# SSD diagonal term: head-wise hi/lo packed stationary operand, decay exponential with fused bias, and the matching PSUM layout and evacuation

A Trainium2 kernel in Tile, reviewed for correctness before it was run.

## The reference

~~~python
import math
import jax, jax.numpy as jnp
from jax import lax
import numpy as np
D_MODEL = 2048
BATCH = 1
SEQ = 512
DEPTH = 2
N_MIXERS = 2
NORM_EPS = 1e-6
ATT_HEADS = 16
ATT_HEAD_DIM = 128
ATT_WIDTH = ATT_HEADS * ATT_HEAD_DIM
IDX_HEADS = 16
IDX_HEAD_DIM = 64
TOPK_MAX = 256
Q_BLOCK = 128
A_IN = 4 * ATT_WIDTH + IDX_HEADS * IDX_HEAD_DIM + IDX_HEAD_DIM + IDX_HEADS
REL_BUCKETS = 32
REL_MAX_DIST = 128
SSM_EXPAND = 2
SSM_INNER = SSM_EXPAND * D_MODEL
SSM_HEAD_DIM = 64
SSM_HEADS = SSM_INNER // SSM_HEAD_DIM
SSM_GROUPS = 8
SSM_STATE = 128
SSM_CONV = 4
SSM_CHUNK = 128
SSM_CONV_CH = SSM_INNER + 2 * SSM_GROUPS * SSM_STATE
B_IN = SSM_INNER + SSM_CONV_CH + SSM_HEADS
N_A_LAYERS = (DEPTH + N_MIXERS - 1) // N_MIXERS
N_B_LAYERS = DEPTH // N_MIXERS
kernel_name = "hybrid_dsa_ssd_interleaved"
def rmsnorm(x, w):
    xf = x.astype(jnp.float32)
    y = xf * lax.rsqrt(jnp.mean(xf * xf, axis=-1, keepdims=True) + NORM_EPS)
    return (y * w.astype(jnp.float32)).astype(x.dtype)
def rel_bucket(n):
    n = jnp.maximum(n, 0)
    max_exact = REL_BUCKETS // 2
    nf = jnp.maximum(n, 1).astype(jnp.float32)
    large = max_exact + (jnp.log(nf / max_exact) / math.log(REL_MAX_DIST / max_exact)
                         * (REL_BUCKETS - max_exact)).astype(jnp.int32)
    large = jnp.minimum(large, REL_BUCKETS - 1)
    return jnp.where(n < max_exact, n, large)
def dsa_mixer(h, w_in, w_out, rel_bias):
    b, s, _ = h.shape
    proj = h @ w_in
    sizes = [ATT_WIDTH, ATT_WIDTH, ATT_WIDTH, ATT_WIDTH, IDX_HEADS * IDX_HEAD_DIM, IDX_HEAD_DIM, IDX_HEADS]
    offs = list(np.cumsum(sizes)[:-1])
    q, k, v, g, iq, ik, iw = jnp.split(proj, offs, axis=-1)
    q = q.reshape(b, s, ATT_HEADS, ATT_HEAD_DIM)
    k = k.reshape(b, s, ATT_HEADS, ATT_HEAD_DIM)
    v = v.reshape(b, s, ATT_HEADS, ATT_HEAD_DIM)
    iq = iq.reshape(b, s, IDX_HEADS, IDX_HEAD_DIM)
    iw = iw * (IDX_HEADS ** -0.5 * IDX_HEAD_DIM ** -0.5)
    topk = min(TOPK_MAX, s // 4)
    nblk = s // Q_BLOCK
    pos = jnp.arange(s, dtype=jnp.int32)
    scale = ATT_HEAD_DIM ** -0.5
    def blockify(a):
        return jnp.moveaxis(a.reshape(b, nblk, Q_BLOCK, *a.shape[2:]), 1, 0)
    def attend_block(args):
        qb, iqb, iwb, tb = args
        dots = jnp.einsum('bqhd,bsd->bqsh', iqb, ik)
        score = jnp.einsum('bqsh,bqh->bqs', jax.nn.relu(dots), iwb).astype(jnp.float32)
        causal = pos[None, :] <= tb[:, None]
        score = jnp.where(causal[None], score, -jnp.inf)
        _, idx = lax.top_k(score, topk)
        valid = idx <= tb[None, :, None]
        k_sel = jax.vmap(lambda kb, ib: kb[ib])(k, idx)
        v_sel = jax.vmap(lambda vb, ib: vb[ib])(v, idx)
        bias = rel_bias[rel_bucket(tb[None, :, None] - idx)]
        logits = (jnp.einsum('bqhd,bqkhd->bqhk', qb, k_sel).astype(jnp.float32) * scale
                  + jnp.swapaxes(bias, -1, -2).astype(jnp.float32))
        logits = jnp.where(valid[:, :, None, :], logits, -jnp.inf)
        p = jax.nn.softmax(logits, axis=-1).astype(v.dtype)
        return jnp.einsum('bqhk,bqkhd->bqhd', p, v_sel)
    out = lax.map(attend_block, (blockify(q), blockify(iq), blockify(iw), pos.reshape(nblk, Q_BLOCK)))
    out = jnp.moveaxis(out, 0, 1).reshape(b, s, ATT_WIDTH)
    return (out * jax.nn.silu(g)) @ w_out
def segsum(a):
    t = a.shape[-1]
    cs = jnp.cumsum(a, axis=-1)
    diff = cs[..., :, None] - cs[..., None, :]
    mask = jnp.tril(jnp.ones((t, t), dtype=bool))
    return jnp.where(mask, diff, -jnp.inf)
def ssd_scan(xdt, adt, bm, cm):
    b, s, nh, p = xdt.shape
    ng, n = bm.shape[-2:]
    r = nh // ng
    c, l = s // SSM_CHUNK, SSM_CHUNK
    x_ = xdt.reshape(b, c, l, ng, r, p)
    a_ = adt.reshape(b, c, l, ng, r).transpose(0, 3, 4, 1, 2)
    b_ = bm.reshape(b, c, l, ng, n).astype(jnp.float32)
    c_ = cm.reshape(b, c, l, ng, n).astype(jnp.float32)
    a_cs = jnp.cumsum(a_, axis=-1)
    lmat = jnp.exp(segsum(a_))
    cb = jnp.einsum('bclgn,bcsgn->bgcls', c_, b_)
    y_diag = jnp.einsum('bgcls,bgrcls,bcsgrp->bclgrp', cb, lmat, x_)
    decay_states = jnp.exp(a_cs[..., -1:] - a_cs)
    states = jnp.einsum('bclgn,bgrcl,bclgrp->bcgrpn', b_, decay_states, x_)
    chunk_decay = jnp.exp(a_cs[..., -1])
    def step(carry, inp):
        st, dec = inp
        return carry * dec[..., None, None] + st, carry
    init = jnp.zeros((b, ng, r, p, n), jnp.float32)
    _, prev = lax.scan(step, init, (jnp.moveaxis(states, 1, 0), jnp.moveaxis(chunk_decay, 3, 0)))
    prev = jnp.moveaxis(prev, 0, 1)
    y_off = jnp.einsum('bclgn,bcgrpn,bgrcl->bclgrp', c_, prev, jnp.exp(a_cs))
    return (y_diag + y_off).reshape(b, s, nh, p)
def ssd_mixer(h, w_in, conv_w, conv_b, dt_bias, a_log, d_skip, norm_w, w_out):
    b, s, _ = h.shape
    proj = h @ w_in
    z = proj[..., :SSM_INNER]
    xbc = proj[..., SSM_INNER:SSM_INNER + SSM_CONV_CH]
    dt = proj[..., SSM_INNER + SSM_CONV_CH:]
    xbc = lax.conv_general_dilated(xbc, conv_w[:, None, :].astype(xbc.dtype), window_strides=(1,),
                                   padding=[(SSM_CONV - 1, 0)], dimension_numbers=('NWC', 'WIO', 'NWC'),
                                   feature_group_count=SSM_CONV_CH) + conv_b
    xbc = jax.nn.silu(xbc)
    xs = xbc[..., :SSM_INNER].reshape(b, s, SSM_HEADS, SSM_HEAD_DIM)
    gn = SSM_GROUPS * SSM_STATE
    bm = xbc[..., SSM_INNER:SSM_INNER + gn].reshape(b, s, SSM_GROUPS, SSM_STATE)
    cm = xbc[..., SSM_INNER + gn:].reshape(b, s, SSM_GROUPS, SSM_STATE)
    dt = jax.nn.softplus((dt + dt_bias).astype(jnp.float32))
    a = -jnp.exp(a_log.astype(jnp.float32))
    xf = xs.astype(jnp.float32)
    y = ssd_scan(xf * dt[..., None], dt * a, bm, cm)
    y = y + xf * d_skip.astype(jnp.float32)[:, None]
    y = y.reshape(b, s, SSM_INNER).astype(h.dtype)
    y = rmsnorm(y * jax.nn.silu(z), norm_w)
    return y @ w_out
def setup_inputs(seed: int = 0) -> dict:
    key = jax.random.key(seed)
    ks = jax.random.split(key, 16)
    f32 = jnp.float32
    x = jax.random.normal(ks[0], (BATCH, SEQ, D_MODEL), f32)
    norm_w = 1.0 + 0.02 * jax.random.normal(ks[1], (DEPTH, D_MODEL), f32)
    a_w_in = jax.random.normal(ks[2], (N_A_LAYERS, D_MODEL, A_IN), f32) * D_MODEL ** -0.5
    a_w_out = jax.random.normal(ks[3], (N_A_LAYERS, ATT_WIDTH, D_MODEL), f32) * ATT_WIDTH ** -0.5
    rel_bias = 0.5 * jax.random.normal(ks[4], (REL_BUCKETS, ATT_HEADS), f32)
    b_w_in = jax.random.normal(ks[5], (N_B_LAYERS, D_MODEL, B_IN), f32) * D_MODEL ** -0.5
    b_conv_w = jax.random.normal(ks[6], (N_B_LAYERS, SSM_CONV, SSM_CONV_CH), f32) * SSM_CONV ** -0.5
    b_conv_b = 0.01 * jax.random.normal(ks[7], (N_B_LAYERS, SSM_CONV_CH), f32)
    dt0 = jnp.exp(jax.random.uniform(ks[8], (N_B_LAYERS, SSM_HEADS), f32,
                                     math.log(1e-3), math.log(1e-1)))
    b_dt_bias = dt0 + jnp.log(-jnp.expm1(-dt0))
    b_a_log = jnp.log(jax.random.uniform(ks[9], (N_B_LAYERS, SSM_HEADS), f32, 1.0, 16.0))
    b_d = 1.0 + 0.1 * jax.random.normal(ks[10], (N_B_LAYERS, SSM_HEADS), f32)
    b_norm_w = 1.0 + 0.02 * jax.random.normal(ks[11], (N_B_LAYERS, SSM_INNER), f32)
    b_w_out = jax.random.normal(ks[12], (N_B_LAYERS, SSM_INNER, D_MODEL), f32) * SSM_INNER ** -0.5
    final_norm_w = 1.0 + 0.02 * jax.random.normal(ks[13], (D_MODEL,), f32)
    return {"x": x, "norm_w": norm_w, "a_w_in": a_w_in, "a_w_out": a_w_out, "rel_bias": rel_bias,
            "b_w_in": b_w_in, "b_conv_w": b_conv_w, "b_conv_b": b_conv_b, "b_dt_bias": b_dt_bias,
            "b_a_log": b_a_log, "b_d": b_d, "b_norm_w": b_norm_w, "b_w_out": b_w_out,
            "final_norm_w": final_norm_w}
def reference(x, norm_w, a_w_in, a_w_out, rel_bias, b_w_in, b_conv_w, b_conv_b, b_dt_bias,
              b_a_log, b_d, b_norm_w, b_w_out, final_norm_w):
    for i in range(DEPTH):
        h = rmsnorm(x, norm_w[i])
        j = i // N_MIXERS
        if i % N_MIXERS == 0:
            x = x + dsa_mixer(h, a_w_in[j], a_w_out[j], rel_bias)
        else:
            x = x + ssd_mixer(h, b_w_in[j], b_conv_w[j], b_conv_b[j], b_dt_bias[j], b_a_log[j],
                              b_d[j], b_norm_w[j], b_w_out[j])
    return rmsnorm(x, final_norm_w)
_drawn_inputs = setup_inputs
def setup_inputs(seed=0):
    import zlib
    import numpy as np
    out = dict(_drawn_inputs(seed))
    spreads = {}
    factors = {'b_conv_b': 5.589, 'b_norm_w': 4.043, 'final_norm_w': 2.774}
    for name, (base, spread) in spreads.items():
        noise = np.random.default_rng([zlib.crc32(name.encode()), seed]).standard_normal(out[name].shape)
        drawn = base * np.exp(spread * noise) if base else spread * noise
        out[name] = __import__('jax').numpy.asarray(drawn.astype(out[name].dtype))
    for name, factor in factors.items():
        out[name] = (out[name] * factor).astype(out[name].dtype)
    return out
~~~

## The kernel before

This version passed the check below.

Parts that the change does not touch are left out, as marked.

~~~python
import math
from contextlib import ExitStack
import numpy as np
import concourse.bass as bass
import concourse.tile as tile
from concourse import mybir
from concourse._compat import with_exitstack
F32 = mybir.dt.float32
F32R = mybir.dt.float32r
AF = mybir.ActivationFunctionType
ALU = mybir.AluOpType
AX = mybir.AxisListType.X
P = 128
S = 512
D = 2048
KD = D // P
NB = S // P
HA = 16
HI = 64
TOPK = 128
EPS = 1e-6
INNER = 4096
KI = INNER // P
HB = 64
G = 8
STATE = 128
LEAD = 3
HOP = 2
WARM = 12
NEG = -1e30
FILL = -1e37
GONE = -3e38
C_NW0, C_NW1, C_FW, C_BNW, C_CW, C_CB, C_D = 0, 16, 32, 48, 80, 272, 320
NCOLS = 352
# ... lines 35 to 51 left out
):
    nc = tc.nc
    ve, sc, te, gp, sy = nc.vector, nc.scalar, nc.tensor, nc.gpsimd, nc.sync
    const = ctx.enter_context(tc.tile_pool(name="const", bufs=1))
    raw_pool = ctx.enter_context(tc.tile_pool(name="raw", bufs=3))
    slots = ctx.enter_context(tc.tile_pool(name="slots", bufs=86))
    small = ctx.enter_context(tc.tile_pool(name="small", bufs=24))
    banks = ctx.enter_context(tc.tile_pool(name="banks", bufs=8, space=bass.MemoryType.PSUM))
    dram = ctx.enter_context(tc.tile_pool(name="dram", bufs=1, space=bass.MemoryType.DRAM))
    ctx.enter_context(tc.manual_schedule())
    def T(name, dt=F32):
        return slots.tile([P, S], dt, tag="u", name=name)
    def SM(name, n=4):
        return small.tile([P, 4], F32, tag="sm", name=name)[:, :n]
    def PS(name):
        return banks.tile([P, S], F32, tag="s", name=name)
    def f(ap):
        return ap.bitcast(F32)
    def mul(out, a, b):
        ve.tensor_tensor(out=out, in0=a, in1=b, op=ALU.mult)
    def add(out, a, b):
        ve.tensor_tensor(out=out, in0=a, in1=b, op=ALU.add)
    def sub(out, a, b):
        ve.tensor_tensor(out=out, in0=a, in1=b, op=ALU.subtract)
    def split(hi, lo, src):
        sc.copy(out=hi, in_=src)
        yield HOP
        sub(lo, src, f(hi))
    def split_scaled(name, src, col):
        hi, lo = T(name + "h", F32R), T(name + "l", F32R)
        sc.activation(out=hi, in_=src, func=AF.Copy, scale=col)
# ... lines 83 to 85 left out
    ones = const.tile([P, P], F32, name="ones")
# ... lines 87 to 90 left out
    cols = const.tile([P, NCOLS], F32, name="cols")
    heads = const.tile([HB, 2], F32, name="heads")
    sy.dma_start(out=cols, in_=cols_in)
    ve.tensor_scalar(out=cols[:, C_CW:C_D], in0=cols[:, C_CW:C_D], scalar1=0.5, scalar2=None, op0=ALU.mult)
    def col(base, k):
        return cols[:, base + k : base + k + 1]
    ident = const.tile([P, P], F32, name="ident")
    tri = const.tile([P, P], F32, name="tri")
    cmax = const.tile([P, P], F32, name="cmax")
    m0 = const.tile([P, P], F32, name="m0")
# ... lines 101 to 110 left out
    rbc = const.tile([P, S], F32, name="rbc")
    rcol = const.tile([P, 4], F32, name="rcol")
    qscale = const.tile([P, 4], F32, name="qscale")
    iwc = const.tile([P, NB, HA], F32, name="iwc")
    dt_tok = const.tile([P, NB, HB], F32, name="dt_tok")
    naloc = const.tile([P, NB, HB], F32, name="naloc")
    dtd = const.tile([P, 2, HB], F32, name="dtd")
    negA = const.tile([HB, 1], F32, name="negA")
# ... lines 119 to 134 left out
    class Dense:
# ... lines 136 to 143 left out
        def load(self, c, eng=sy):
            r = raw_pool.tile([P, 16 * P], F32, tag="raw", name="raw")
# ... lines 146 to 169 left out
        def mm(self, u, kk):
# ... lines 171 to 180 left out
            if self.packed:
                te.matmul(out[: 2 * m], w[2], xh[:, ts], start=first, stop=last, skip_group_check=True)
                te.matmul(out[:m], w[0], xl[:, ts], start=False, stop=last, skip_group_check=True)
            else:
                te.matmul(out[:m], w[0], xh[:, ts], start=first, stop=False)
                te.matmul(out[:m], w[0], xl[:, ts], start=False, stop=False)
                te.matmul(out[:m], w[1], xh[:, ts], start=False, stop=last)
            if kk == 3 and u not in self.keep:
                del held[u]
            if last:
                run(self.evac(out if self.packed else out[:m]))
    class TokenMajor:
        given, early = None, None
# ... lines 194 to 196 left out
        def load(self, c, eng=sy):
            r = raw_pool.tile([P, 16 * P], F32, tag="raw", name="raw")
# ... lines 199 to 201 left out
        def split_hi(self, u):
            self.w[u] = [T("wh", F32R), T("wl", F32R)]
            sc.copy(out=self.w[u][0], in_=self.raw[u])
        def split_lo(self, u):
            sub(self.w[u][1], self.raw.pop(u), f(self.w[u][0]))
        def mm(self, u, b):
            if u == 0 and b == 0:
                self.acc = [PS("acc") for _ in range(NB)]
            wh, wl = self.w[u]
            xh, xl = self.operand(u)
            bs, out = slice(b * P, (b + 1) * P), self.acc[b]
            te.matmul(out, xh[:, bs], wh, start=u == 0, stop=False)
            te.matmul(out, xh[:, bs], wl, start=False, stop=False)
            te.matmul(out, xl[:, bs], wh, start=False, stop=u == 15)
            if b == NB - 1:
                del self.w[u]
# ... lines 218 to 231 left out
    def rms_chain(acc, count, want_cols, done):
        ss = PS("ss")
        for b in range(NB):
            te.matmul(ss[:, b : b + 1], acc[:, b * P : (b + 1) * P], ones[:, 0:1], start=True, stop=True)
        r = yield from rsqrt_cols(ss[:, :4], count)
        yield 4
        bc = PS("bc")
        for b in range(NB):
            te.matmul(bc[:, b * P : (b + 1) * P], r[:, b : b + 1].to_broadcast([P, P]), ident,
                      start=True, stop=True)
        ve.tensor_copy(out=rbc, in_=bc)
        if want_cols:
            ve.tensor_copy(out=rcol, in_=r)
        if done:
            done()
    def rsqrt_cols(ss, count):
        n = ss.shape[1]
        v, r, t = SM("v", n), SM("r", n), SM("t", n)
        ve.tensor_scalar(out=v, in0=ss, scalar1=1.0 / count, scalar2=EPS, op0=ALU.mult, op1=ALU.add)
        sc.activation(out=t, in_=v, func=AF.Sqrt)
        yield HOP
        ve.reciprocal(out=r, in_=t)
        mul(t, v, r)
        mul(t, t, r)
        ve.tensor_scalar(out=t, in0=t, scalar1=-0.5, scalar2=1.5, op0=ALU.mult, op1=ALU.add)
        mul(r, r, t)
        return r
    class SquareSum:
        def __init__(self):
            self.acc = None
        def push(self, x):
            q = T("sq")
            sc.activation(out=q, in_=x, func=AF.Square)
            yield HOP
            if self.acc is None:
                self.acc = q
            else:
                add(self.acc, self.acc, q)
    xf, xhl = {}, {}
    def load_x(k, eng):
        xf[k] = T("x")
        eng.dma_start(out=xf[k], in_=xT[k])
    def prep_x(k):
        xhl[k] = yield from split_scaled("x", xf[k], col(C_NW0, k))
    opA = lambda k: xhl[k]
    sum0 = SquareSum()
    def square_x():
        for k in range(KD):
            yield from sum0.push(xf.pop(k))
            yield 1
        yield 4
# ... lines 283 to 285 left out
    bias_scr = dram.tile([HA, P * 385], F32, name="bias_scr")
    def bias_setup():
# ... lines 288 to 290 left out
        yield 16
        r = PS("r")
        te.matmul(r[:HA, :384], rel[:32, :HA], oh[:32, :384], start=True, stop=True)
        rs, c0 = T("rs"), SM("c0", 1)
        ve.tensor_copy(out=c0[:HA], in_=r[:HA, 0:1])
        ve.tensor_scalar(out=rs[:HA, :384], in0=r[:HA, :384], scalar1=c0[:HA], scalar2=None, op0=ALU.subtract)
        dst = bias_scr.rearrange("h (p m) -> h p m", m=385)[:, :, 0:384]
        sy.dma_start(out=dst, in_=rs[:HA, None, :384].to_broadcast([HA, P, 384]))
    def bias_load(h):
        b = T("bias")
        src = bias_scr[h : h + 1, 127 : 127 + P * 384]
        src = src.rearrange("o (p m) -> (o p) m", m=384)[:, 0:256]
# ... lines 303 to 308 left out
    def evac_iq(t):
        def go(ps):
            a, b = T("iqa", F32R), T("iqb", F32R)
            for q, h, l in ((a, slice(0, HI), slice(HI, P)), (b, slice(HI, P), slice(0, HI))):
                sc.copy(out=q[h, :384], in_=ps[h])
                yield HOP
                sub(q[l, :384], ps[h], f(q[h, :384]))
            iqhl[t] = (a, b)
        return go
    def evac_idx(ps):
        ik, iw = T("ik"), T("iw")
        mul(ik[:HI], ps[:HI], rbc[:HI])
        mul(iw[HI : HI + HA], ps[HI : HI + HA], rbc[HI : HI + HA])
        hi, lo = T("ikh", F32R), T("ikl", F32R)
        yield 1
        yield from split(hi[:HI], lo[:HI], ik[:HI])
        sy.dma_start(out=f(hi[HI:]), in_=f(hi[:HI]))
        sy.dma_start(out=f(lo[HI:]), in_=f(lo[:HI]))
        ikhl.extend([hi, lo])
        spawn(index_thread(iw), 14)
    def index_thread(iw):
        pt = PS("iwt")
        for b in range(NB):
            te.transpose(pt[:, b * HA : (b + 1) * HA], iw[HI : HI + HA, b * P : (b + 1) * P],
                         ident[HI : HI + HA, HI : HI + HA])
        ve.tensor_tensor(out=iwc, in0=pt[:, : NB * HA].rearrange("p (b h) -> p b h", h=HA),
                         in1=rcol[:, :, None].to_broadcast([P, NB, HA]), op=ALU.mult)
        ve.tensor_scalar(out=iwc, in0=iwc, scalar1=(HA * HI) ** -0.5, scalar2=None, op0=ALU.mult)
        yield 1
        hi, lo = ikhl
        for i in range(1, NB):
# ... lines 340 to 342 left out
            for h in range(HA):
                q = iqhl[h // 2][h % 2]
                r = slice((h % 2) * HI, (h % 2 + 1) * HI)
                qs = slice((i - 1) * P, i * P)
                ps = PS("dots")
                te.matmul(ps[:, :w], q[:, qs], hi[:, :w], start=True, stop=False)
                te.matmul(ps[:, :w], q[r, qs], lo[r, :w], start=False, stop=True)
                rl = T("relu")
                yield 1
                sc.activation(out=rl[:, :w], in_=ps[:, :w], func=AF.Relu)
                yield HOP
                if h == 0:
                    ve.tensor_scalar(out=s[:, :w], in0=rl[:, :w], scalar1=iwc[:, i, h : h + 1], scalar2=None,
                                     op0=ALU.mult)
                else:
                    ve.scalar_tensor_tensor(out=s[:, :w], in0=rl[:, :w], scalar=iwc[:, i, h : h + 1],
                                            in1=s[:, :w], op0=ALU.mult, op1=ALU.add)
            dg = s[:, i * P : w]
            ve.tensor_tensor(out=dg, in0=dg, in1=cmax, op=ALU.min)
            spawn(topk_thread(i, w))
        iqhl.clear()
        ikhl.clear()
    def topk_thread(i, w):
        s = score.pop(i)
        for r in range(TOPK // 8):
            m8 = small.tile([P, 8], F32, tag="m8", name="m8")
# ... lines 369 to 375 left out
    def silu_from(ps, out):
        zr, t = T("zr"), T("th")
        ve.scalar_tensor_tensor(out=zr, in0=ps, scalar=0.5, in1=rbc, op0=ALU.mult, op1=ALU.mult)
        yield 1
        sc.activation(out=t, in_=zr, func=AF.Tanh)
        yield HOP
        ve.scalar_tensor_tensor(out=out, in0=t, scalar=1.0, in1=zr, op0=ALU.add, op1=ALU.mult)
    def evac_g(h):
        def go(ps):
            s = T("silug")
            yield from silu_from(ps, s)
            if h in o_wait:
                o = o_wait.pop(h)
                mul(o, o, s)
                og[h] = o
            else:
                silu_g[h] = s
        return go
    def evac_q(h):
        def go(ps):
            hi, lo = T("qh", F32R), T("ql", F32R)
            bias_t[h] = bias_load(h)
            yield from split(hi, lo, ps)
            qhl[h] = (hi, lo)
        return go
    def evac_k(h):
        def go(ps):
            kf, hi, lo = T("kf"), T("kh", F32R), T("kl", F32R)
            mul(kf, ps, rbc)
            yield 1
            yield from split(hi, lo, kf)
            khl[h] = (hi, lo)
            spawn(head_thread(h), 3)
        return go
    def evac_v(grp):
        def go(ps, b):
            hi, lo = T("vh", F32R), T("vl", F32R)
            vhl[grp, b] = (hi, lo)
            sc.activation(out=hi, in_=ps, func=AF.Copy, scale=rcol[:, b : b + 1])
            yield HOP
            ve.scalar_tensor_tensor(out=lo, in0=ps, scalar=rcol[:, b : b + 1], in1=f(hi), op0=ALU.mult,
                                    op1=ALU.subtract)
        return go
    def head_thread(h):
        qh, ql = qhl.pop(h)
        kh, kl = khl.pop(h)
        bias = bias_t.pop(h)
        la, lb, lc = T("la"), T("lb"), T("lc")
        prob = {3: la, 0: lb[:, :P], 2: lb[:, P:], 1: lc[:, : 2 * P]}
        for grp in ((3,), (2, 0), (1,)):
            ps = PS("sps")
            for i in grp:
                w = (i + 1) * P
                o = ps[:, P:] if i == 2 else ps[:, :w]
                qs = slice(i * P, w)
                te.matmul(o, qh[:, qs], kh[:, :w], start=True, stop=False)
                te.matmul(o, qh[:, qs], kl[:, :w], start=False, stop=False)
                te.matmul(o, ql[:, qs], kh[:, :w], start=False, stop=True)
            yield 2
            for i in grp:
                w = (i + 1) * P
                o = ps[:, P:] if i == 2 else ps[:, :w]
                l = prob[i]
                nm, sm = SM("nm", 1), SM("sm", 1)
                ve.scalar_tensor_tensor(out=l[:, :w], in0=o, scalar=qscale[:, i : i + 1],
                                        in1=(sel[i][:, :w] if i else m0), op0=ALU.mult, op1=ALU.add)
                if i:
                    add(l[:, w - 2 * P : w], l[:, w - 2 * P : w], bias)
                else:
                    add(l[:, :P], l[:, :P], bias[:, P:])
                yield 1
                ve.tensor_reduce(out=nm, in_=l[:, :w], op=ALU.max, axis=AX, negate=True)
                yield 1
                sc.activation(out=l[:, :w], in_=l[:, :w], func=AF.Exp, bias=nm, accum_out=sm)
                yield HOP
                ve.reciprocal(out=sm, in_=sm)
                ve.tensor_scalar(out=l[:, :w], in0=l[:, :w], scalar1=sm, scalar2=None, op0=ALU.mult)
# ... lines 453 to 455 left out
        for grp in ((0,), (1, 3), (2,)):
            ps = PS("ptp")
            n = 0
            hi, lo = T("pth", F32R), T("ptl", F32R)
# ... lines 460 to 466 left out
            yield 2
            yield from split(hi[:, :n], lo[:, :n], ps[:, :n])
            yield 1
        yield 3
        o = PS("av")
        for j in range(NB):
            hs = slice((h % 4) * P, (h % 4 + 1) * P)
            vh, vl = vhl[h // 4, j]
            ph, pl = pt[j]
            te.matmul(o[:, j * P :], vh[:, hs], ph, start=j == 0, stop=False, skip_group_check=True)
            te.matmul(o[:, j * P :], vh[:, hs], pl, start=False, stop=False, skip_group_check=True)
            te.matmul(o[:, j * P :], vl[:, hs], ph, start=False, stop=j == NB - 1, skip_group_check=True)
            if h % 4 == 3:
                del vhl[h // 4, j]
        res = T("og")
        yield 2
        if h in silu_g:
            mul(res, o, silu_g.pop(h))
            og[h] = res
        else:
            sc.copy(out=res, in_=o)
            o_wait[h] = res
    def og_convert_thread():
        for h in range(HA):
            while h not in og:
                yield 1
            x = og.pop(h)
            hi, lo = T("ogh", F32R), T("ogl", F32R)
            yield from split(hi, lo, x)
            oghl[h] = (hi, lo)
        sel.clear()
    x1_scr = dram.tile([KD, P, S], F32, name="x1_scr")
# ... lines 499 to 503 left out
    def evac_oa(j):
        def go(ps):
            x1 = xres.pop(j)
            add(x1, x1, ps)
            sy.dma_start(out=x1_scr[j], in_=x1)
            if j + 2 < KD:
                res_load(xT, j + 2)
            if j < KD - 1:
                yield 1
            x1hl[j] = yield from split_scaled("x1", x1, col(C_NW1, j))
            yield from sum1.push(x1)
            if j == KD - 1:
# ... lines 516 to 518 left out
    r_scr = dram.tile([HB, 768], F32, name="r_scr")
    dt_ready = [False]
    def evac_dt(ps):
        H = slice(0, HB)
        v, v2 = T("dtv")[H], T("dtl")[H]
        sc.copy(out=v2, in_=ps[HB:])
        yield HOP
        add(v, v2, ps[H])
        mul(v, v, rbc[H])
        yield 2
        ve.tensor_scalar(out=v, in0=v, scalar1=heads[:, 0:1], scalar2=None, op0=ALU.add)
        a, u, z, w, pz = T("a")[H], T("uu")[H], T("z")[H], T("w")[H], T("pz")[H]
        yield 1
        sc.activation(out=a, in_=v, func=AF.Abs)
        yield 1
        sc.activation(out=u, in_=a, func=AF.Exp, scale=-1.0)
        yield HOP
        ve.tensor_scalar(out=z, in0=u, scalar1=2.0, scalar2=None, op0=ALU.add)
        for c in range(2 * NB):
            yield 2
            ve.reciprocal(out=w[:, c * 64 : (c + 1) * 64], in_=z[:, c * 64 : (c + 1) * 64])
        yield 2
        mul(z, u, w)
        mul(w, z, z)
        yield 2
        ve.tensor_scalar(out=pz, in0=w, scalar1=1.0 / 15, scalar2=1.0 / 13, op0=ALU.mult, op1=ALU.add)
        for c in (11, 9, 7, 5, 3, 1):
            mul(pz, pz, w)
            ve.tensor_scalar(out=pz, in0=pz, scalar1=1.0 / c, scalar2=None, op0=ALU.add)
            yield 3
        mul(pz, pz, z)
        ve.tensor_scalar(out=v, in0=v, scalar1=0.0, scalar2=None, op0=ALU.max)
        yield 3
        dt = T("dt")[H]
        ve.scalar_tensor_tensor(out=dt, in0=pz, scalar=2.0, in1=v, op0=ALU.mult, op1=ALU.add)
        sc.activation(out=negA, in_=heads[:, 1:2], func=AF.Exp)
        yield HOP
        ve.tensor_scalar(out=negA, in0=negA, scalar1=-1.0, scalar2=None, op0=ALU.mult)
        ad, one = a, u
# ... lines 558 to 561 left out
        for c in range(NB):
            t = T("scan")[H]
            n = S - c * P
            ve.tensor_tensor_scan(out=t[:, :n], data0=one[:, :n], data1=ad[:, c * P :], initial=0.0,
                                  op0=ALU.mult, op1=ALU.add)
            scans.append(t)
            yield 2
# ... lines 569 to 571 left out
        yield 8
        pt = PS("dtp")
        for c in range(NB):
            te.transpose(pt[:, c * HB : (c + 1) * HB], dt[:, c * P : (c + 1) * P], ident[H, H])
            te.transpose(pt[:, 256 + c * HB : 256 + (c + 1) * HB], scans[c][:, :P], ident[H, H])
        yield 2
        ve.tensor_copy(out=dt_tok, in_=pt[:, :256].rearrange("p (c h) -> p c h", h=HB))
        ve.tensor_scalar(out=naloc, in0=pt[:, 256:].rearrange("p (c h) -> p c h", h=HB), scalar1=-1.0, scalar2=None,
                         op0=ALU.mult)
        end = PS("end")
        for c, last in ((0, 2 * P - 1), (1, P - 1)):
            te.matmul(end[:, c * HB : (c + 1) * HB], scans[c][:, last : last + 1].to_broadcast([HB, P]), ident[H, H],
                      start=True, stop=True)
        yield 2
        ve.tensor_tensor(out=dtd, in0=end[:, : 2 * HB].rearrange("p (c h) -> p c h", h=HB), in1=naloc[:, :2], op=ALU.add)
        yield 1
        sc.activation(out=dtd, in_=dtd, func=AF.Exp)
        yield HOP
        ve.tensor_tensor(out=dtd, in0=dtd, in1=dt_tok[:, :2], op=ALU.mult)
        dt_ready[0] = True
    opB = lambda k: x1hl[k]
    bhl, chl, cbt, state_in, xs, xdt, yoff, decay, bcl = {}, {}, {}, {}, {}, {}, {}, {}, {}
    zs, yy, yg, yghl = {}, {}, {}, {}
    def conv_silu(ps, ct, out):
        rw, hh = T("rw"), T("hh")
        mul(rw, ps, rbc)
        yield 1
        sc.activation(out=hh, in_=rw, func=AF.Identity, scale=col(C_CW, 4 * ct + 3), bias=col(C_CB, ct))
        yield HOP
        for d in (1, 2, 3):
            ve.scalar_tensor_tensor(out=hh[:, d:], in0=rw[:, : S - d], scalar=col(C_CW, 4 * ct + 3 - d),
                                    in1=hh[:, d:], op0=ALU.mult, op1=ALU.add)
            yield 1
        t = rw
        sc.activation(out=t, in_=hh, func=AF.Tanh)
        yield HOP
        ve.scalar_tensor_tensor(out=out, in0=t, scalar=1.0, in1=hh, op0=ALU.add, op1=ALU.mult)
    def evac_bc(g, which):
        def go(ps):
            v = T("bcv")
            yield from conv_silu(ps, (KI if which is bhl else KI + G) + g, v)
            hi, lo = T("bch", F32R), T("bcl", F32R)
            yield 1
            yield from split(hi, lo, v)
            which[g] = (hi, lo, v)
            if which is chl:
                spawn(cb_thread(g), 11)
        return go
    def cb_thread(g):
        bh, bl, bv = bhl.pop(g)
        ch, cl, _ = chl.pop(g)
        cba, cbb = T("cba"), T("cbb")
        pa, pb = PS("cpa"), PS("cpb")
        for s, pp in ((0, pa[:, :256]), (2, pa[:, 256:]), (1, pb[:, :P]), (3, pb[:, P:256])):
            ss = slice(s * P, (s + 1) * P)
            ls = slice(s * P, (s // 2 + 1) * 256)
            te.matmul(pp, bh[:, ss], ch[:, ls], start=True, stop=False)
            te.matmul(pp, bh[:, ss], cl[:, ls], start=False, stop=False)
            te.matmul(pp, bl[:, ss], ch[:, ls], start=False, stop=True)
            if s == 2:
                yield 1
        for s in range(2):
            te.transpose(pb[:, 256 + s * P : 256 + (s + 1) * P], bv[:, s * P : (s + 1) * P], ident)
        yield 2
        cut = lambda a: a.rearrange("p (e l) -> p e l", l=P)
        tri2 = tri[:, None, :].to_broadcast([P, 2, P])
        ve.tensor_tensor(out=cut(cba)[:, 0:4:2], in0=cut(pa)[:, 0:4:2], in1=tri2, op=ALU.mult)
        sc.copy(out=cut(cba)[:, 1:4:2], in_=cut(pa)[:, 1:4:2])
        yield 1
        ve.tensor_tensor(out=cut(cbb)[:, :2], in0=cut(pb)[:, :2], in1=tri2, op=ALU.mult)
        bth, btl = T("bth", F32R)[:, :256], T("btl", F32R)[:, :256]
        yield from split(bth, btl, pb[:, 256:])
        cbt[g] = [cba[:, :256], cba[:, 256:], cbb[:, :256]]
        state_in[g] = (bth, btl, ch, cl)
    def evac_x(p):
        def go(ps):
            v = T("xs")
            yield from conv_silu(ps, p, v)
            xs[p] = v
        return go
    def evac_z(p):
        def go(ps):
            v = T("zs")
            yield from silu_from(ps, v)
            zs[p] = v
            yield from try_yg(p)
        return go
    yg_scr = dram.tile([KI, P, S], F32, name="yg_scr")
    sum2 = SquareSum()
    SPILL = 24
    def try_yg(p):
        if p in zs and p in yy:
            y = yy.pop(p)
            mul(y, y, zs.pop(p))
            if p < SPILL:
                sy.dma_start(out=yg_scr[p], in_=y)
                yg[p] = None
            else:
                yg[p] = y
            yield 1
            yield from sum2.push(y)
    def bc_load(p):
        ts = []
        for m in range(3):
            t = T("bc")
            src = r_scr[2 * p : 2 * p + 2, 256 * m : 256 * (m + 1)]
            sy.dma_start(out=t.rearrange("p (e l) -> p e l", e=2), in_=src[None].to_broadcast([P, 2, 256]))
            ts.append(t)
        bcl[p] = ts
    heads2 = lambda a: a.rearrange("p (c e d) -> p c e d", e=2, d=64)
    def xdt_make(p, d2):
        ps = PS("xst")
        for c in range(NB):
            te.transpose(ps[:, c * P : (c + 1) * P], xs[p][:, c * P : (c + 1) * P], ident)
        v, hi, lo = T("xdt"), T("xdh", F32R), T("xdl", F32R)
        hs = slice(2 * p, 2 * p + 2)
        yield 2
        ve.tensor_tensor(out=heads2(v), in0=heads2(ps), in1=dt_tok[:, :, hs, None].to_broadcast([P, NB, 2, 64]),
                         op=ALU.mult)
        ve.tensor_tensor(out=heads2(d2), in0=heads2(ps[:, :256]),
                         in1=dtd[:, :, hs, None].to_broadcast([P, 2, 2, 64]), op=ALU.mult)
        yield 1
        yield from split(hi, lo, v)
        xdt[p] = (hi, lo)
    def pairs_thread(p):
        bth, btl, ch, cl = state_in[p // 4]
        d2 = T("xd2")
        for e in range(2):
            yield from xdt_make(p + e, d2[:, 256 * e : 256 * e + 256])
        hi, lo = T("xd2h", F32R), T("xd2l", F32R)
        yield from split(hi, lo, d2)
        yield 8
        st = PS("st")[:, :256]
        blk = lambda a, s: a.rearrange("p (e c d) -> p c e d", e=2, c=2)[:, s]
        for s in range(2):
            ss = slice(s * P, (s + 1) * P)
            te.matmul(st, bth[:, ss], blk(hi, s), start=s == 0, stop=False)
            te.matmul(st, bth[:, ss], blk(lo, s), start=False, stop=False)
            te.matmul(st, btl[:, ss], blk(hi, s), start=False, stop=s == 1)
        sh, sl = T("sth", F32R)[:, :256], T("stl", F32R)[:, :256]
        yield 2
        yield from split(sh, sl, st)
        yield 5
        yo = PS("yo")
        for e in range(2):
            o, es = yo[:, 256 * e : 256 * e + 256], slice(e * P, (e + 1) * P)
            te.matmul(o, sh[:, es], ch[:, 256:], start=True, stop=False)
            te.matmul(o, sh[:, es], cl[:, 256:], start=False, stop=False)
            te.matmul(o, sl[:, es], ch[:, 256:], start=False, stop=True)
        t = T("yo")
        yield 2
        sc.copy(out=t, in_=yo)
        for e in range(2):
            yoff[p + e] = t[:, 256 * e : 256 * e + 256]
    BLOCK = (0, 2, None)
    def m_make(p, m):
        t = bcl[p][m]
        t3 = t.rearrange("p (e l) -> p e l", e=2)
        cb = cbt[p // 4][m]
        if m == 1:
            ex = T("ex")[:, :256]
            for e in range(2):
                r = slice(64 * e, 64 * e + 64)
                sc.activation(out=ex[r], in_=t3[r, e], func=AF.Exp)
            decay[p] = ex
            yield 1
        for e in range(2):
            parts = ((0, 256, BLOCK[m]),) if m < 2 else ((0, P, 1), (P, 256, 3))
            for a, b, s in parts:
                ve.tensor_scalar(out=t3[:, e, a:b], in0=t3[:, e, a:b], scalar1=naloc[:, s, 2 * p + e : 2 * p + e + 1],
                                 scalar2=0.0, op0=ALU.add, op1=ALU.min)
        yield 1
        sc.activation(out=t, in_=t, func=AF.Exp)
        yield HOP
        ve.tensor_tensor(out=t3, in0=t3, in1=cb[:, None, :].to_broadcast([P, 2, 256]), op=ALU.mult)
        hi, lo = T("mh", F32R), T("ml", F32R)
        yield 1
        yield from split(hi, lo, t)
        yield 8
        while m_next[0] != (p, m):
            yield 1
        yield from m_mul(p, m, hi, lo)
    yps = {}
    m_next = [(0, 0)]
    def m_mul(p, m, hi, lo):
        m_next[0] = (p, m + 1) if m < 2 else (p + 1, 0)
        if m == 0:
            yps[p] = (PS("yx"), PS("yl"))
        yx, yl = yps[p]
        xh, xl = xdt[p]
        two = lambda a: a.rearrange("p (e l) -> p e l", e=2)
        if m < 2:
            todo = [(BLOCK[m], yl if m else yx, hi, lo, True, False)]
        else:
            todo = [(1, two(yx)[:, :, P:], two(hi)[:, :, :P], two(lo)[:, :, :P], False, True),
                    (3, two(yl)[:, :, P:], two(hi)[:, :, P:], two(lo)[:, :, P:], False, True)]
        for s, out, mh, ml, first, last in todo:
            ss = slice(s * P, (s + 1) * P)
            te.matmul(out, xh[:, ss], mh, start=first, stop=False, skip_group_check=True)
            te.matmul(out, xh[:, ss], ml, start=False, stop=False, skip_group_check=True)
            te.matmul(out, xl[:, ss], mh, start=False, stop=last, skip_group_check=True)
        if m == 2:
            v = T("yy")
            while p not in yoff:
                yield 1
            yield 2
            x = xs.pop(p)
            del yps[p]
            late = slice(256, 512)
            mul(v[:, late], yoff.pop(p), decay.pop(p))
            ve.scalar_tensor_tensor(out=v[:, late], in0=x[:, late], scalar=col(C_D, p), in1=v[:, late],
                                    op0=ALU.mult, op1=ALU.add)
            yield 1
            for e in range(2):
                r, es = slice(64 * e, 64 * e + 64), slice(256 * e, 256 * e + 256)
                ve.scalar_tensor_tensor(out=v[r, :256], in0=x[r, :256], scalar=col(C_D, p)[r], in1=yx[r, es],
                                        op0=ALU.mult, op1=ALU.add)
                add(v[r, late], v[r, late], yl[r, es])
                yield 1
            yy[p] = v
            xdt.pop(p)
            bcl.pop(p)
            yield from try_yg(p)
    PACE = 11
    def ssd_thread():
        while not dt_ready[0]:
            yield 1
        bc_load(0)
        due = 0
        for p in range(KI):
            if p % 2 == 0 and p not in started:
                while p + 1 not in xs or p // 4 not in state_in:
                    yield 1
                started.add(p)
                spawn(pairs_thread(p), 0)
            if p + 1 < KI:
                bc_load(p + 1)
            while p not in xdt:
                yield 1
            for m in range(3):
                while now[0] < due:
                    yield 1
                due = now[0] + PACE
                spawn(m_make(p, m), 0)
                if p % 2 == 1 and m == 0 and p + 2 in xs and p + 1 < KI and (p + 1) // 4 in state_in:
                    started.add(p + 1)
                    spawn(pairs_thread(p + 1), 0)
            if p % 4 == 3 and p // 4 > 0:
                cbt.pop(p // 4 - 1)
                state_in.pop(p // 4 - 1)
    started = set()
    opO = lambda k: yghl[k]
    ygr = {}
    def yg_reload(p):
        if yg[p] is None:
            ygr[p] = T("ygr")
            sy.dma_start(out=ygr[p], in_=yg_scr[p])
        else:
            ygr[p] = yg[p]
    def yg_convert(p):
        yghl[p] = yield from split_scaled("yg", ygr.pop(p), col(C_BNW, p))
    x2 = {}
    sum3 = SquareSum()
    def residual_ob(t, ps, j, ts):
        mul(t, ps, rbc[:, ts])
        add(t, t, xres[j][:, ts])
    def evac_ob(j):
        def go(ps):
            t = PS("x2p") if j >= KD - 5 else T("x2")
            residual_ob(t, ps, j, slice(0, S))
            del xres[j]
            if j + 2 < KD:
                res_load(x1_scr, j + 2)
            yield 1
            yield from sum3.push(t)
            sc.activation(out=t, in_=t, func=AF.Copy, scale=col(C_FW, j))
            x2[j] = t
        return go
    def evac_last(half):
        def go(ps):
            j = KD - 1
            ts = slice(256 * half, 256 * half + 256)
            if half == 0:
                x2[j] = T("x2")
            t = x2[j][:, ts]
            residual_ob(t, ps, j, ts)
            q = T("sq")[:, :256]
            sc.activation(out=q, in_=t, func=AF.Square)
            sc.activation(out=t, in_=t, func=AF.Copy, scale=col(C_FW, j))
            yield HOP if half else 6
            ss = PS("ss")
            for b in range(2):
                c = slice(ts.start + b * P, ts.start + (b + 1) * P)
                te.matmul(ss[:, b : b + 1], sum3.acc[:, c], ones[:, 0:1], start=True, stop=False)
                te.matmul(ss[:, b : b + 1], q[:, b * P : (b + 1) * P], ones[:, 0:1], start=False, stop=True)
            r = yield from rsqrt_cols(ss[:, :2], D)
            yield 1 if half else 6
            bc = PS("bc")
            for b in range(2):
                te.matmul(bc[:, b * P : (b + 1) * P], r[:, b : b + 1].to_broadcast([P, P]), ident,
                          start=True, stop=True)
            rf = T("rf")[:, :256]
            sc.copy(out=rf, in_=bc[:, :256])
            yield 1
            for j in range(0, KD, 2):
                o = T("out")
                for e in range(2):
                    mul(o[:, 256 * e : 256 * e + 256], x2[j + e][:, ts], rf)
                sy.dma_start(out=outT[j : j + 2, :, ts].rearrange("j p l -> p j l"),
                             in_=o.rearrange("p (j l) -> p j l", j=2))
# ... lines 882 to 885 left out
    EARLY_TILES = 5
    for t in range(8):
        dense(wa[t], P, 16, opA, evac_iq(t), t0=P, early=t if t < EARLY_TILES else None)
        if t == EARLY_TILES - 1:
            for u in range(4):
# ... lines 891 to 907 left out
    for j in range(KD):
        dense(wao[j], P, 16, lambda k: oghl[k], evac_oa(j))
    u_b = mark()
    dense(wbd, HB, 16, opB, evac_dt, packed=True)
# ... lines 912 to 929 left out
    u_end = mark()
    at_unit(40, lambda: spawn(bias_setup(), 0))
    at_unit(17, lambda: spawn(square_x(), 0))
    at_unit(u_fill_a, lambda: spawn(og_convert_thread(), 0))
    at_unit(u_out_a - 2, lambda: [res_load(xT, j) for j in range(2)])
    at_unit(u_b - 4, lambda: sy.dma_start(out=heads, in_=heads_in))
    at_unit(u_b, lambda: spawn(ssd_thread(), 1))
    EARLY = 18
    def convert_thread():
# ... lines 939 to 942 left out
        for p in range(KI):
# ... lines 944 to 951 left out
            if p < EARLY:
                yield 4
            else:
                yield 1
    at_unit(u_out_b - 24, lambda: spawn(convert_thread(), 0))
    at_unit(u_out_b + 5, lambda: spawn(rms_chain(sum2.acc, INNER, False, x1hl.clear), 0))
    at_unit(u_out_b + 1, lambda: [res_load(x1_scr, j) for j in range(2)])
    chunks = [(d, c) for d in tiles if d.early is None for c in range(1 if d.given else d.nk // 16)]
    nxt_chunk = [0]
    def load_next(eng=sy):
# ... lines 962 to 1031 left out
def kernel(**inputs):
# ... lines 1033 to 1066 left out
    args = [nc.dram_tensor(n, x.shape, _mybir.dt.from_np(x.dtype), kind="ExternalInput").ap()
            for n, x in arrays.items()]
    args.append(nc.dram_tensor("out_0_dram", (KD, P, S), F32, kind="ExternalOutput").ap())
# ... lines 1070 to 1075 left out
~~~

## The change

The change cuts TensorE and VectorE work in the SSD chunk product. For each head of a pair, the hi and lo halves of `xdt` are packed side by side into one 128-column stationary tile, so one matmul yields both partial products on opposite partition halves and no rows go to the wrong head. The decay shift moves into the bias of the ScalarE `Exp`, and the clamp becomes `min(.,1)` fused with the multiply by `cb`. The evacuation adds the two partition halves and then the decayed inter-chunk term.

~~~diff
--- before.py
+++ after.py
@@ -682,18 +682,24 @@
     def xdt_make(p, d2):
         ps = PS("xst")
         for c in range(NB):
             te.transpose(ps[:, c * P : (c + 1) * P], xs[p][:, c * P : (c + 1) * P], ident)
-        v, hi, lo = T("xdt"), T("xdh", F32R), T("xdl", F32R)
+        v = T("xdt")
         hs = slice(2 * p, 2 * p + 2)
         yield 2
         ve.tensor_tensor(out=heads2(v), in0=heads2(ps), in1=dt_tok[:, :, hs, None].to_broadcast([P, NB, 2, 64]),
                          op=ALU.mult)
         ve.tensor_tensor(out=heads2(d2), in0=heads2(ps[:, :256]),
                          in1=dtd[:, :, hs, None].to_broadcast([P, 2, 2, 64]), op=ALU.mult)
         yield 1
-        yield from split(hi, lo, v)
-        xdt[p] = (hi, lo)
+        st = [T("xdhl", F32R) for _ in range(2)]
+        part = lambda e, lo: st[e].rearrange("p (c h d) -> p c h d", h=2, d=64)[:, :, lo ^ e]
+        for e in range(2):
+            sc.copy(out=part(e, 0), in_=heads2(v)[:, :, e])
+        yield HOP
+        for e in range(2):
+            sub(part(e, 1), heads2(v)[:, :, e], f(part(e, 0)))
+        xdt[p] = st
     def pairs_thread(p):
         bth, btl, ch, cl = state_in[p // 4]
         d2 = T("xd2")
         for e in range(2):
@@ -737,14 +743,14 @@
             yield 1
         for e in range(2):
             parts = ((0, 256, BLOCK[m]),) if m < 2 else ((0, P, 1), (P, 256, 3))
             for a, b, s in parts:
-                ve.tensor_scalar(out=t3[:, e, a:b], in0=t3[:, e, a:b], scalar1=naloc[:, s, 2 * p + e : 2 * p + e + 1],
-                                 scalar2=0.0, op0=ALU.add, op1=ALU.min)
-        yield 1
-        sc.activation(out=t, in_=t, func=AF.Exp)
-        yield HOP
-        ve.tensor_tensor(out=t3, in0=t3, in1=cb[:, None, :].to_broadcast([P, 2, 256]), op=ALU.mult)
+                sc.activation(out=t3[:, e, a:b], in_=t3[:, e, a:b], func=AF.Exp,
+                              bias=naloc[:, s, 2 * p + e : 2 * p + e + 1])
+            yield 1
+        yield 1
+        ve.scalar_tensor_tensor(out=t3, in0=t3, scalar=1.0, in1=cb[:, None, :].to_broadcast([P, 2, 256]),
+                                op0=ALU.min, op1=ALU.mult)
         hi, lo = T("mh", F32R), T("ml", F32R)
         yield 1
         yield from split(hi, lo, t)
         yield 8
@@ -755,40 +761,41 @@
     m_next = [(0, 0)]
     def m_mul(p, m, hi, lo):
         m_next[0] = (p, m + 1) if m < 2 else (p + 1, 0)
         if m == 0:
-            yps[p] = (PS("yx"), PS("yl"))
-        yx, yl = yps[p]
-        xh, xl = xdt[p]
-        two = lambda a: a.rearrange("p (e l) -> p e l", e=2)
+            yps[p] = (PS("y0"), PS("y1"))
+        ys = yps[p]
         if m < 2:
-            todo = [(BLOCK[m], yl if m else yx, hi, lo, True, False)]
+            todo = [(BLOCK[m], 256 * m, 0, 256, m == 0, False)]
         else:
-            todo = [(1, two(yx)[:, :, P:], two(hi)[:, :, :P], two(lo)[:, :, :P], False, True),
-                    (3, two(yl)[:, :, P:], two(hi)[:, :, P:], two(lo)[:, :, P:], False, True)]
-        for s, out, mh, ml, first, last in todo:
-            ss = slice(s * P, (s + 1) * P)
-            te.matmul(out, xh[:, ss], mh, start=first, stop=False, skip_group_check=True)
-            te.matmul(out, xh[:, ss], ml, start=False, stop=False, skip_group_check=True)
-            te.matmul(out, xl[:, ss], mh, start=False, stop=last, skip_group_check=True)
+            todo = [(1, P, 0, P, False, False), (3, 256 + P, P, P, False, True)]
+        for s, o, a, n, first, last in todo:
+            for e in range(2):
+                x = xdt[p][e][:, s * P : (s + 1) * P]
+                out = ys[e][:, o : o + n]
+                te.matmul(out, x, hi[:, 256 * e + a : 256 * e + a + n], start=first, stop=False,
+                          skip_group_check=True)
+                te.matmul(out, x, lo[:, 256 * e + a : 256 * e + a + n], start=False, stop=last,
+                          skip_group_check=True)
         if m == 2:
             v = T("yy")
             while p not in yoff:
                 yield 1
-            yield 2
             x = xs.pop(p)
             del yps[p]
             late = slice(256, 512)
-            mul(v[:, late], yoff.pop(p), decay.pop(p))
-            ve.scalar_tensor_tensor(out=v[:, late], in0=x[:, late], scalar=col(C_D, p), in1=v[:, late],
-                                    op0=ALU.mult, op1=ALU.add)
-            yield 1
+            t = yoff.pop(p)
+            mul(t, t, decay.pop(p))
+            yield 2
             for e in range(2):
-                r, es = slice(64 * e, 64 * e + 64), slice(256 * e, 256 * e + 256)
-                ve.scalar_tensor_tensor(out=v[r, :256], in0=x[r, :256], scalar=col(C_D, p)[r], in1=yx[r, es],
+                r, q = slice(64 * e, 64 * e + 64), slice(64 - 64 * e, 128 - 64 * e)
+                ve.scalar_tensor_tensor(out=v[r], in0=x[r], scalar=col(C_D, p)[r], in1=ys[e][r],
                                         op0=ALU.mult, op1=ALU.add)
-                add(v[r, late], v[r, late], yl[r, es])
-                yield 1
+                yield 1
+                add(v[r], v[r], ys[e][q])
+                yield 1
+            add(v[:, late], v[:, late], t)
+            yield 1
             yy[p] = v
             xdt.pop(p)
             bcl.pop(p)
             yield from try_yg(p)
~~~

## The check

The check is the build for the chip, then a run in the instruction-level simulator with its race detector on. The run must end, and the outputs must be finite and agree with the reference within bounds. The ways it can end:

A. it passes
B. a data race: two accesses to the same memory (SBUF, PSUM or DRAM) that nothing orders, a PSUM bank conflict among them
C. a semaphore race: a wait that different increments can meet, or an increment or clear that is not ordered with a wait and can change what the wait sees
D. deadlock or hang: instructions wait on each other for ever, whether the build finds the cycle, the simulator stops, or the run times out
E. NaN or inf turns up in an output or on the way
F. wrong values: finite, but they differ from the reference by more than the check allows
G. a read of memory that was never written or still holds another tile's data, or an access out of bounds
H. the build refuses the kernel: no space, an operand or instruction that the hardware rules do not allow, or a check of the builder such as low-precision accumulation
I. the chip stops the program with an error

## The review, before the run

**PSUM accumulation (`y0`, `y1`).** Each bank now holds one head with column = token.
- m=0 writes columns 0:256 with `start=first`, which is true only for `m == 0`.
- m=1 writes 256:512 with `start=False`.
- m=2 adds to 128:256 (s=1) and 384:512 (s=3).

The Trainium skill's PSUM page says a first matmul clears the written-bits of the whole 2 KiB bank in the quadrants it writes. The output covers all 128 partitions, so m=1 finds clear bits and overwrites. A second `start` at m=1 would have cleared the bits under columns 128:256, which m=2 must still add to; the code avoids that. `m_next` fixes the order 0, 1, 2, and no yield lies between its update and the matmuls. All 512 columns are written before they are read.

**Packing.** `part(e, lo)` selects half `lo ^ e`. Tile 0 is [hi|lo] and tile 1 is [lo|hi] in each 128-column chunk. Head 0's hi product lands on partitions 0:64 and its lo product on 64:128; head 1 is mirrored. `r` and `q` give (0:64, 64:128) and (64:128, 0:64), which match. The lo·lo product is now included too, which does no harm. Both halves are written as F32R before `xdt[p] = st`.

**Moving slices.** `256 * e + a` selects head e of `hi`/`lo`. For m=2, a=0 pairs with s=1 and a=128 with s=3, the same blocks `m_make` shifts with `naloc`. These are correct.

**Operand rules.** `add(v[r], v[r], ys[e][q])` has one SBUF and one PSUM input with different start partitions. The start-partition rule on the skill's VectorE page concerns two SBUF inputs, and only one PSUM tensor is read. The `scalar_tensor_tensor` operands have two free dims, [2, 256], with a zero step in `cb`. The activation bias is a [P, 1] column. No fault found.

**Evacuation.** `t = yoff * decay` in place touches only this p's half of the shared `yo` tile. `v[r]` covers both halves and all 512 columns before `add(v[:, late], ...)`. The sum equals the old one. `decay` is taken from `t3` before the in-place `Exp`, in order on ScalarE.

**Slots and pace.**
- `xdt_make` still uses three slots, and two PSUM banks per p remain.
- `m_make` has the same total of yields: 2+1+1+2+8 against 1+2+1+2+8.
- The tail of `m_mul` grows from 5 to 7 ticks, and the `yo` tile lives about 4 ticks longer after the wait.
- With `PACE = 11` (33 ticks per p) the banks of successive p do not pile up further. Pressure on the 86 slots near the final conversion is the small remaining risk.

**Numerics, the place deserving least trust.** The old code clamped the exponent to 0 before `Exp`. The new code exponentiates `t + naloc` unclamped. Below the diagonal the exponent is at most 0. On the masked side (l < s) it is the positive sum of A·dt over up to 127 steps. With A up to 16 and dt averaging about 0.15 in the largest heads, that reaches about 300, far above 88.7, so several of the 64 heads give +inf.

`op0=ALU.min` with 1.0 then turns inf into 1 before the multiply by `cb`, which `tri` has zeroed there, so 0·inf never occurs. The diagonal blocks are masked in all three tiles: `cut(cba)[:, 0:4:2]` and `cut(cbb)[:, :2]`. No inf reaches `split` or a matmul. The output is finite; this would fail only if a transient inf inside an intermediate tile is itself refused. The stated condition is on the outputs.

**Races.** All new accesses are ordinary tile accesses, so their dependencies are tracked. In-place updates stay within one instruction. No manual semaphore is added.

Chances: A 0.57, B 0.01, C 0.01, D 0.05, E 0.25, F 0.05, G 0.02, H 0.03, I 0.01.

Forecast: A

## The result

The version produced NaN or inf.

~~~text
NonfiniteError: dt.float32@bc_9873_set:[[512, 128], [1, 256]]_acted has 83 nonfinite elements, 0.2532958984375%
~~~

## The repair

A later version passed the same check. Against the failing version:

~~~diff
--- before.py
+++ after.py
@@ -107,19 +107,19 @@
     gp.affine_select(out=cmax, in_=cmax, pattern=[[-1, P]], compare_op=ALU.is_ge, fill=FILL,
                      base=0, channel_multiplier=1)
     gp.affine_select(out=m0, in_=m0, pattern=[[-1, P]], compare_op=ALU.is_ge, fill=NEG,
                      base=0, channel_multiplier=1)
     rbc = const.tile([P, S], F32, name="rbc")
     rcol = const.tile([P, 4], F32, name="rcol")
     qscale = const.tile([P, 4], F32, name="qscale")
     iwc = const.tile([P, NB, HA], F32, name="iwc")
     dt_tok = const.tile([P, NB, HB], F32, name="dt_tok")
-    naloc = const.tile([P, NB, HB], F32, name="naloc")
+    aloc = const.tile([P, NB, HB], F32, name="aloc")
     dtd = const.tile([P, 2, HB], F32, name="dtd")
     negA = const.tile([HB, 1], F32, name="negA")
     threads = []
     now = [0]
     def spawn(gen, delay=1):
         threads.append([now[0] + delay, gen])
     def run(gen):
         if gen is not None:
             spawn(gen, 0)
@@ -570,26 +570,26 @@
         for o, src in ((0, r0[:, : 2 * P]), (256, r2[:, : 2 * P]), (512, r1[:, :P]), (640, r3[:, :P])):
             sy.dma_start(out=r_scr[:, o : o + src.shape[1]], in_=src)
         yield 8
         pt = PS("dtp")
         for c in range(NB):
             te.transpose(pt[:, c * HB : (c + 1) * HB], dt[:, c * P : (c + 1) * P], ident[H, H])
             te.transpose(pt[:, 256 + c * HB : 256 + (c + 1) * HB], scans[c][:, :P], ident[H, H])
         yield 2
         ve.tensor_copy(out=dt_tok, in_=pt[:, :256].rearrange("p (c h) -> p c h", h=HB))
-        ve.tensor_scalar(out=naloc, in0=pt[:, 256:].rearrange("p (c h) -> p c h", h=HB), scalar1=-1.0, scalar2=None,
-                         op0=ALU.mult)
+        ve.tensor_copy(out=aloc, in_=pt[:, 256:].rearrange("p (c h) -> p c h", h=HB))
         end = PS("end")
         for c, last in ((0, 2 * P - 1), (1, P - 1)):
             te.matmul(end[:, c * HB : (c + 1) * HB], scans[c][:, last : last + 1].to_broadcast([HB, P]), ident[H, H],
                       start=True, stop=True)
         yield 2
-        ve.tensor_tensor(out=dtd, in0=end[:, : 2 * HB].rearrange("p (c h) -> p c h", h=HB), in1=naloc[:, :2], op=ALU.add)
+        ve.tensor_tensor(out=dtd, in0=end[:, : 2 * HB].rearrange("p (c h) -> p c h", h=HB), in1=aloc[:, :2],
+                         op=ALU.subtract)
         yield 1
         sc.activation(out=dtd, in_=dtd, func=AF.Exp)
         yield HOP
         ve.tensor_tensor(out=dtd, in0=dtd, in1=dt_tok[:, :2], op=ALU.mult)
         dt_ready[0] = True
     opB = lambda k: x1hl[k]
     bhl, chl, cbt, state_in, xs, xdt, yoff, decay, bcl = {}, {}, {}, {}, {}, {}, {}, {}, {}
     zs, yy, yg, yghl = {}, {}, {}, {}
     def conv_silu(ps, ct, out):
@@ -738,24 +738,24 @@
             ex = T("ex")[:, :256]
             for e in range(2):
                 r = slice(64 * e, 64 * e + 64)
                 sc.activation(out=ex[r], in_=t3[r, e], func=AF.Exp)
             decay[p] = ex
             yield 1
         for e in range(2):
             parts = ((0, 256, BLOCK[m]),) if m < 2 else ((0, P, 1), (P, 256, 3))
             for a, b, s in parts:
-                sc.activation(out=t3[:, e, a:b], in_=t3[:, e, a:b], func=AF.Exp,
-                              bias=naloc[:, s, 2 * p + e : 2 * p + e + 1])
-            yield 1
-        yield 1
-        ve.scalar_tensor_tensor(out=t3, in0=t3, scalar=1.0, in1=cb[:, None, :].to_broadcast([P, 2, 256]),
-                                op0=ALU.min, op1=ALU.mult)
+                sc.activation(out=t3[:, e, a:b], in_=t3[:, e, a:b], func=AF.Relu, scale=-1.0,
+                              bias=aloc[:, s, 2 * p + e : 2 * p + e + 1])
+            yield 1
+        sc.activation(out=t, in_=t, func=AF.Exp, scale=-1.0)
+        yield HOP
+        ve.tensor_tensor(out=t3, in0=t3, in1=cb[:, None, :].to_broadcast([P, 2, 256]), op=ALU.mult)
         hi, lo = T("mh", F32R), T("ml", F32R)
         yield 1
         yield from split(hi, lo, t)
         yield 8
         while m_next[0] != (p, m):
             yield 1
         yield from m_mul(p, m, hi, lo)
     yps = {}
     m_next = [(0, 0)]
~~~

## Why

**The fault.** In `m_make`, the old code clamped the exponent before the exponential. `ve.tensor_scalar(... scalar2=0.0, op0=ALU.add, op1=ALU.min)` formed min(a_cs[l] − a_cs[s], 0), and `Exp` ran on that. The change removes that step and writes

`sc.activation(out=t3[:, e, a:b], in_=t3[:, e, a:b], func=AF.Exp, bias=naloc[...])`

so `Exp` sees the unclamped difference. The clamp returns one instruction later as `op0=ALU.min` with `scalar=1.0`. In real arithmetic the two orders agree. In fp32 the new order first produces and stores exp of a positive number.

**Where it is positive.** `bc_load` fills `t` with running sums along l, and `naloc` holds the negated sum at s. The sums fall as the token index grows. For l ≥ s the difference is at most 0. For l < s, the masked half of each diagonal block, it is the positive sum of up to 127 steps of |A|·dt. fp32 `Exp` overflows above about 88.7.

**The message.** `bc_9873_set:[[512, 128], [1, 256]]` is 128 partitions by 256 columns of a 512-wide tile named `bc`, and `_acted` points to an activation. 83 / 32768 is 0.2532958984375 %, the figure printed.
- The parts with m < 2 have this shape.
- The parts with m = 2 are 128 columns wide, and `ex` covers 64 partitions.
- `evac_last` also reads a `bc[:, :256]`, but that tile repeats one row on every partition, so a count of 83 would not fit it.

The count suits the far corner of a masked triangle. The pairs with s − l ≥ 116 number 12·13/2 = 78, and those with s − l ≥ 115 number 91. The exponent then passes 88.7 after about 115 steps, a mean of about 0.77 per step. That is an inference, but it agrees with `b_a_log`, which allows A up to 16.

The simulator stopped at the activation's result. For these entries the later `ALU.min` and the zeros of `cb` did not come into play.

**The repair.** The cure is the pair

`func=AF.Relu, scale=-1.0, bias=aloc[...]` and then `sc.activation(out=t, in_=t, func=AF.Exp, scale=-1.0)`.

The first computes max(a_cs[s] − a_cs[l], 0). The second gives exp of its negative, which never exceeds 1. The clamp again precedes the exponential, now on ScalarE, so the infinities are never created. This cures the overflow rather than hiding it.

`naloc` becomes `aloc` because the negative scale needs the un-negated sum as bias. The `ALU.subtract` in `dtd` keeps that value the same after the sign change. The plain `tensor_tensor` multiply follows because `min` with 1.0 is no longer needed. None of these would remove the fault alone.

The packing in `xdt_make`, the `y0`/`y1` layout and matmul order in `m_mul`, and the evacuation are untouched by the repair and passed with it, so they have no part in the failure.

**Not settled.** The pattern is the same for m = 0 and m = 1 and shows no offset, so it does not tell m = 0 from m = 1, nor which head. Whether the failing version's outputs would have been right if the simulator had gone on is not run.

## On a chip

Probably no harm: by the code, an overflowed entry would be cut to 1 by `op0=ALU.min` and then multiplied by a `cb` entry that `tri` set to zero. This rests on the code alone; nothing shown gives the value the chip's `Exp` returns for large finite inputs, or says how VectorE's `min` treats an infinity, and no chip run is shown.

## The review in hindsight

The review named the cause and chose another letter. It saw that the new code "exponentiates `t + naloc` unclamped", found the masked side, compared the sum with 88.7 and concluded that several heads "give +inf". It put 0.25 on E.

The step that went wrong is "The output is finite; this would fail only if a transient inf inside an intermediate tile is itself refused. The stated condition is on the outputs." It gave the condition on the outputs more weight than ending E of the check, which reads "NaN or inf turns up in an output or on the way", and so treated the refusal of a transient infinity as the lesser risk.

The kernel gave a hint before any run. Its mask constants are finite where the reference uses `-jnp.inf`: `NEG = -1e30` and `FILL = -1e37`; `GONE = -3e38` is finite too. The passing version also clamped to 0 before `Exp`, and `evac_dt` takes `AF.Abs` and `scale=-1.0` before its own `Exp`. In these places the overflow risk was removed before the exponential. The change departed from that and relied on an infinity being harmless.

The findings on the PSUM bits, the packing and the evacuation stand: the repair left all of that code alone and passed.

## What to carry to other kernels

When a clamp is moved from before an exponential to after it, compute the largest argument on the masked or discarded entries too, and compare it with 88.7 for fp32. In this run the simulator rejected a nonfinite activation result, although later code was written to clamp it and mask it away. To move the clamp to ScalarE, apply `Relu` with negated scale and the matching bias first, then `Exp` with scale −1, so the argument never exceeds 0.
